# A change to a kernel

A Trainium2 kernel in Tile for eight cores. Each change is traced through the code before it is run; then its result is given, and at the end why.

## The inputs

From the reference program:

~~~python
D_MODEL = 1024
BATCH = 1
SEQ = 1024
DEPTH = 2
CTX_LEN = 256
GRID_W = 64
EPS = 1e-6
FOURIER_GROUPS = 4
FOURIER_GD = 64
FOURIER_W = FOURIER_GROUPS * FOURIER_GD
ATT_HEADS = 8
ATT_KV_HEADS = 2
ATT_GROUP = ATT_HEADS // ATT_KV_HEADS
HEAD_DIM = 64
ATT_W = ATT_HEADS * HEAD_DIM
ATT_KV_W = ATT_KV_HEADS * HEAD_DIM
HG_HEADS = 4
HG_DK = 64
HG_DV = 64
HG_W = HG_HEADS * HG_DK
MIX_W = FOURIER_W + ATT_W + HG_W
OFF_FOURIER = 0
OFF_Q = OFF_FOURIER + FOURIER_W
OFF_K = OFF_Q + ATT_W
OFF_V = OFF_K + ATT_KV_W
OFF_FF = OFF_V + ATT_KV_W
OFF_FB = OFF_FF + HG_W
OFF_I = OFF_FB + HG_W
OFF_HQ = OFF_I + HG_W
OFF_G = OFF_HQ + HG_W
PROJ_W = OFF_G + HG_W
D_FF = -(-8 * D_MODEL // (3 * 256)) * 256
ROPE_THETA = 10000.0
Q_BLOCK = 128
HG_CHUNK = 64
kernel_name = "hybrid_fourier_gqa_hgrn2_dit_prefix"
_drawn_inputs = setup_float32
def setup_float32(seed: int = 0) -> dict:
    key = jax.random.key(0)
    ks = jax.random.split(key, 18)
    nrm = jax.random.normal
    f32 = jnp.float32
    return {
        "x": nrm(ks[0], (BATCH, SEQ, D_MODEL), f32),
        "c": nrm(ks[1], (BATCH, D_MODEL), f32),
        "ctx": nrm(ks[2], (BATCH, CTX_LEN, D_MODEL), f32),
        "c_ctx": nrm(ks[3], (D_MODEL,), f32),
        "w_ada": nrm(ks[4], (DEPTH, D_MODEL, 6 * D_MODEL), f32) * D_MODEL ** -0.5,
        "b_ada": nrm(ks[5], (DEPTH, 6 * D_MODEL), f32) * 0.02,
        "w_in": nrm(ks[6], (DEPTH, D_MODEL, PROJ_W), f32) * D_MODEL ** -0.5,
        "w_four": nrm(ks[7], (DEPTH, FOURIER_W, FOURIER_W), f32) * FOURIER_W ** -0.5,
        "q_norm": 1.0 + 0.02 * nrm(ks[8], (DEPTH, HEAD_DIM), f32),
        "k_norm": 1.0 + 0.02 * nrm(ks[9], (DEPTH, HEAD_DIM), f32),
        "hg_lb_logits": 0.5 * nrm(ks[10], (2, DEPTH, HG_W), f32),
        "hg_norm": 1.0 + 0.02 * nrm(ks[11], (DEPTH, HG_DV), f32),
        "w_out": nrm(ks[12], (DEPTH, MIX_W, D_MODEL), f32) * MIX_W ** -0.5,
        "w_gate": nrm(ks[13], (DEPTH, D_MODEL, D_FF), f32) * D_MODEL ** -0.5,
        "w_up": nrm(ks[14], (DEPTH, D_MODEL, D_FF), f32) * D_MODEL ** -0.5,
        "w_down": nrm(ks[15], (DEPTH, D_FF, D_MODEL), f32) * D_FF ** -0.5,
        "final_norm": 1.0 + 0.02 * nrm(ks[16], (D_MODEL,), f32),
    }
def setup_float32(seed=0):
    import zlib
    import numpy as np
    out = dict(_drawn_inputs(seed))
    spreads = {}
    factors = {'ctx': 3.187, 'q_norm': 8.0, 'k_norm': 8.0, 'hg_norm': 8.0, 'final_norm': 2.841}
    for name, (base, spread) in spreads.items():
        noise = np.random.default_rng([zlib.crc32(name.encode()), seed]).standard_normal(out[name].shape)
        drawn = base * np.exp(spread * noise) if base else spread * noise
        out[name] = __import__('jax').numpy.asarray(drawn.astype(out[name].dtype))
    for name, factor in factors.items():
        out[name] = (out[name] * factor).astype(out[name].dtype)
    return out
def setup_inputs():
    return {k: jnp.asarray(v).astype(jnp.bfloat16) for k, v in setup_float32(0).items()}
~~~

## The kernel

This version passes the check below. Parts that the changes do not touch are left out, as marked.

~~~python
import contextlib
import numpy as np
import ml_dtypes
import concourse.bass as bass
from concourse import mybir
AF = mybir.ActivationFunctionType
ALU = mybir.AluOpType
AX = mybir.AxisListType
BF = mybir.dt.bfloat16
F16 = mybir.dt.float16
F32 = mybir.dt.float32
PSUM = bass.MemoryType.PSUM
ALL = ("core_a", "core_b", "hbm")
G = [list(range(8))]
EPS = 1e-6
L0, L1 = 0, 1
NX, NC_, T = 128, 32, 160
WBUFS = 9
EXTRA = 10
def input_shard_spec():
    return {
        "x": (None, ALL, None),
        "ctx": (None, ALL, None),
        "c": (None, ALL),
        "c_ctx": (ALL,),
        "w_ada": (None, ALL, None),
        "hg_lb_logits": (None, None, ("core_a", "core_b")),
    }
def _decay_sums():
    m = np.zeros((128, 8, 128), np.float32)
    for t in range(128):
# ... lines 32 to 44 left out
        m[t + 1:, 7, t] = 1
    return m
def _masks():
    s = np.arange(128)[:, None]
    t = np.arange(128)[None, :]
    lev = [(s // (2 * l) == t // (2 * l)) & ((s // l) % 2 != (t // l) % 2) for l in (8, 16, 32, 64)]
    out = [(s // 8 == t // 8) & (s <= t), *lev[:3], (s // 8 == t // 8) & (s >= t), lev[3]]
    return np.stack(out, 1).astype(np.float32)
def _fourier():
    f = np.arange(64)[:, None, None, None]
# ... lines 55 to 61 left out
    def second(n):
        nb = n // 8
        b = np.arange(nb)[:, None, None]
        np_ = 8 * np.arange(nb)[None, None, :] + np.arange(8)[None, :, None]
        ang = 2 * np.pi * b * np_ / n
        return np.stack([np.cos(ang), np.sin(ang)], 2) / np.sqrt(n * 64.0)
    return np.stack(wa), second(1024), second(256)
def _rope():
    fr = 10000.0 ** (-np.arange(0, 32, 2) / 32.0)
# ... lines 71 to 82 left out
    for p in range(128):
        if (p % 32) < 16:
            rot[p + 16, p] = -1
        else:
            rot[p - 16, p] = 1
    return out, rot
def kernel(tc, ins, outs):
    nc = tc.nc
    st = contextlib.ExitStack()
    with st:
        _body(tc, nc, ins, outs, st)
def _body(tc, nc, ins, outs, st):
    pers = st.enter_context(tc.tile_pool(name="pers", bufs=1))
    work = st.enter_context(tc.tile_pool(name="work", bufs=1))
    small = st.enter_context(tc.tile_pool(name="small", bufs=2))
    arena = st.enter_context(tc.tile_pool(name="arena", bufs=1))
    wring = st.enter_context(tc.tile_pool(name="wring", bufs=WBUFS))
    sm = st.enter_context(tc.tile_pool(name="sm", bufs=8, space=PSUM))
    V, S, P, PE, SY = nc.vector, nc.scalar, nc.gpsimd, nc.tensor, nc.sync
    S.preload_act_table_set("natural_log_exp_and_others")
    bf_np, f16_np = ml_dtypes.bfloat16, np.float16
    def const(name, arr, dt, np_dt, eng=None):
        d = nc.inline_tensor(np.ascontiguousarray(arr.astype(np_dt)), name=name)
        t = pers.tile(list(arr.shape), dt, name=name + "_s")
        (eng or SY).dma_start(out=t[:], in_=d[:])
        return t
    def at(off, shape, dt, name):
        return arena.tile(shape, dt, name=name, tag=name, offset=off)
    x_in = at(40960, [128, 1024], BF, "x_in")
    c_in = at(43008, [32, 1024], BF, "c_in")
    SY.dma_start(out=x_in[:], in_=ins["x"][0])
    identb = const("identb", np.eye(128), BF, bf_np, S)
    crow = pers.tile([2, 128], BF, name="crow")
    SY.dma_start(out=crow[0:1, :], in_=ins["c"][:])
    S.dma_start(out=crow[1:2, :], in_=ins["c_ctx"][:].unsqueeze(0))
    SY.dma_start(out=c_in[:], in_=ins["ctx"][0])
    rows = pers.tile([102, 128], BF, name="rows")
    for i, nm in ((96, "q_norm"), (98, "k_norm"), (100, "hg_norm")):
        S.dma_start(out=rows[i:i + 2, :].rearrange("a (b f) -> a b f", b=2), in_=ins[nm][:].unsqueeze(1).broadcast_to([2, 2, 64]))
    BA, QN, KN, HN, FN, LBR = 0, 96, 98, 100, 102, 110
    def wfill(w, src):
        SY.dma_start(out=w[:], in_=src.rearrange("(k p) n -> p k n", p=128))
        return w
    def wtile(src, after=None):
        w = wring.tile([128, 8, 256], BF, name="wt", tag="w")
        if after is not None:
            P.tensor_copy(w[0:1, 0, 0:1], after)
        return wfill(w, src)
    def ada_w(l, part, after=None):
        w = wring.tile([128, 2048], BF, name="wa_t", tag="w")
        if after is not None:
            P.tensor_copy(w[0:1, 0:1], after)
        SY.dma_start(out=w[:], in_=ins["w_ada"][l][:, 2048 * part:2048 * part + 2048])
        return w
    IN_ORDER = (3, 1, 2, 6, 4, 5, 7, 0, 8)
    def in_w(l, after=None):
        return {j: wtile(ins["w_in"][l][:, 256 * j:256 * j + 256], after if i > 1 else None) for i, j in enumerate(IN_ORDER)}
    aw = ada_w(0, 0)
    SY.dma_start(out=rows[0:96, :], in_=ins["b_ada"][:].rearrange("l (a b) -> (l a) b", b=128))
    rope_np, rot_np = _rope()
    rot = const("rot", rot_np, F16, f16_np, P)
    pid = P.partition_id()
    rope_d = nc.inline_tensor(np.ascontiguousarray(rope_np.astype(f16_np)), name="rope")
    rope = pers.tile([128, 2, T], F16, name="rope_s")
    for i in range(2):
        P.dma_start(out=rope[:, i, :], in_=rope_d[bass.ds(pid, 1), i].rearrange("o p t -> (o p) t"))
    onesd = pers.tile([128, 128], BF, name="onesd")
    V.memset(onesd[:], 1.0 / 1024)
    ones64 = pers.tile([128, 128], BF, name="ones64")
# ... lines 152 to 154 left out
    epst = pers.tile([128, 1], F32, name="epst")
    V.memset(epst[:], EPS)
    kaug = pers.tile([128, 1280], F16, name="kaug")
    qaug = pers.tile([128, 1280], F16, name="qaug")
    qlev = pers.tile([128, 4, 512], BF, name="qlev")
    vaug = pers.tile([128, 10, 128], F16, name="vaug")
    wa = pers.tile([128, 8, 512], F16, name="wa_s")
# ... lines 162 to 164 left out
    wz = pers.tile([128, 512], BF, name="wz")
    V.memset(wz[:], 0.0)
    def warm(n):
        wm = sm.tile([128, 512], F32, name="wm", tag="sm")
        for _ in range(n):
            PE.matmul(wm[:], onesd[:], wz[:], start=True, stop=True)
    sv = pers.tile([128, 120], F32, name="sv")
    sc = pers.tile([128, 2], F16, name="sc")
    xT = pers.tile([128, 8, T], F32, name="xT")
    tpx = [sm.tile([128, 4, 128], BF, name=f"tpx{i}", tag="sm") for i in range(2)]
    tpc = sm.tile([128, 8, 32], BF, name="tpc", tag="sm")
    tpc_ = sm.tile([128, 2], BF, name="tpcc", tag="sm")
    tp = sm.tile([128, 102], BF, name="tp", tag="sm")
    cv = small.tile([128, 2], F32, name="cv", bufs=1)
    ec = small.tile([128, 2], F32, name="ec", bufs=1)
    with tc.manual_schedule(engines={mybir.EngineType.PE}):
        PE.transpose(tpc_[:], crow[:], identb[0:2, 0:2])
        V.tensor_copy(cv[:], tpc_[:])
        S.activation(ec[:], cv[:], AF.Exp, scale=-1.0)
        S.activation(ec[:], ec[:], AF.Ln, bias=1.0)
        S.activation(ec[:], ec[:], AF.Exp, scale=-1.0)
        V.tensor_mul(sc[:], ec[:], cv[:])
        for a in range(2):
# ... lines 188 to 196 left out
    mods = [pers.tile([128, 48, 2], F32, name=f"mods{i}") for i in range(2)]
    sc1 = [pers.tile([128, 2, 8, 2], F32, name=f"sc1{i}") for i in range(2)]
    def allgather(o, i, pat):
        with tc.collective(replica_groups=G, shared_outs=[o], sems=1) as cc:
            (r,) = cc.sems
            inc = cc.remote_dma_broadcast_einops(o, i, remote_sem=r, repeat=pat)
            cc.wait_inc(r, inc, acquire=[o])
    def alltoall(o, i):
        with tc.collective(replica_groups=G, shared_outs=[o], sems=1) as cc:
            (r,) = cc.sems
            inc = cc.remote_dma_broadcast_einops(o, i, remote_sem=r, rearrange="R P S F -> S P R F")
            cc.wait_inc(r, inc, acquire=[o])
    aps = []
    def ada_piece(aws, j):
        if j == 0:
            aps.append(sm.tile([128, 16 * len(aws), 2], F32, name="ap", tag="sm"))
        for b in range(16):
            PE.matmul(aps[-1][:, 16 * j + b, :], aws[j][:, 128 * b:128 * b + 128], sc[:], start=True, stop=True)
    def ada_done(aws, dt, name):
        ap = aps[-1]
        snd = pers.tile([128, 16 * len(aws), 2], dt, name=name)
        S.copy(snd[:], ap[:])
        return snd
    def ada_share(snd, rv):
        allgather(rv[:], snd[:].rearrange("p a b -> p (a b)"), "R P F -> S P R F")
    def ada_mods(rv, outs_):
        at_ = 0
        for l, b0, nb in outs_:
            o = mods[l][:, b0:b0 + nb, :]
            V.tensor_reduce(o, rv[:, :, 2 * at_:2 * at_ + 2 * nb].rearrange("p r (a b) -> p a b r", b=2), axis=AX.X, op=ALU.add)
            V.tensor_add(o, o, sv[:, BA + 48 * l + b0:BA + 48 * l + b0 + nb].unsqueeze(2).broadcast_to([128, nb, 2]))
            for which, lo in ((0, 8), (1, 32)):
                if b0 <= lo < b0 + nb:
                    V.tensor_scalar(sc1[l][:, which], mods[l][:, lo:lo + 8, :], 1.0, None, ALU.add)
            at_ += nb
    with tc.manual_schedule(engines={mybir.EngineType.PE}):
        ada_piece([aw], 0)
        snd0 = ada_done([aw], F32, "adas0")
        PE.transpose(tp[:], rows[:], identb[0:102, 0:102])
    V.tensor_copy(sv[:, 0:102], tp[:])
    rv0 = pers.tile([128, 8, 32], F32, name="rv0")
    ada_share(snd0, rv0)
    ada_mods(rv0, [(0, 0, 16)])
    win0 = in_w(0, snd0[0:1, 0, 0:1])
    V.tensor_scalar(sv[:, QN:QN + 2], sv[:, QN:QN + 2], 0.125, None, ALU.mult)
    rows2 = pers.tile([16, 128], BF, name="rows2")
    V.memset(rows2[:], 0.0)
    identh = const("identh", np.eye(128), F16, f16_np, SY)
    lb = pers.tile([128, 4], F32, name="lb")
    def late_rows_load(after):
        P.tensor_copy(rows2[0:8, 0:1], after)
        SY.dma_start(out=rows2[0:8, :], in_=ins["final_norm"][:].rearrange("(a b) -> a b", b=128))
        SY.dma_start(out=rows2[8:10, 0:64], in_=ins["hg_lb_logits"][0])
        SY.dma_start(out=rows2[8:10, 64:128], in_=ins["hg_lb_logits"][1])
    def late_rows():
        tp2 = sm.tile([128, 16], BF, name="tp2", tag="sm")
        PE.transpose(tp2[:], rows2[:], identb[0:16, 0:16])
        V.tensor_copy(sv[:, 102:112], tp2[:, 0:10])
        dl = small.tile([128, 1], F32, name="dl")
        V.tensor_sub(dl[:], sv[:, LBR:LBR + 1], sv[:, LBR + 1:LBR + 2])
        S.activation(dl[:], dl[:], AF.Exp)
        V.tensor_scalar(dl[:], dl[:], 1.0, None, ALU.add)
        V.reciprocal(lb[:, 0:1], dl[:])
        V.tensor_scalar(lb[:, 1:2], lb[:, 0:1], -1.0, 1.0, ALU.mult, ALU.add)
    send2 = pers.tile([128, 8, T], F16, name="send2")
    wo = pers.tile([128, 8, 1024], BF, name="wo")
    consts = {}
    def mixer_consts():
        mf = _decay_sums()
        consts["mf"] = const("mfc", mf, F16, f16_np)
        consts["mb"] = const("mbc", mf[::-1, :, ::-1], F16, f16_np)
        consts["masks"] = const("masks", _masks(), BF, bf_np)
        wa_np, c2x_np, c2c_np = _fourier()
        wa_d = nc.inline_tensor(np.ascontiguousarray(wa_np.astype(f16_np)), name="wa")
        P.dma_start(out=wa[0:64], in_=wa_d[bass.ds(pid % 2, 1)].rearrange("o p a f -> (o p) a f"))
        consts["wa"] = wa
        consts["c2x"] = const("c2x", c2x_np, F16, f16_np)
        consts["c2c"] = const("c2c", np.tile(c2c_np, (4, 1, 1, 1)), F16, f16_np)
    def rsqrt(o, i):
        S.activation(o, i, AF.Ln, bias=epst[0:128, :] if o.shape[0] == 128 else epst[96:128, :])
        S.activation(o, o, AF.Exp, scale=-0.5)
    def square(d, n):
        sq = small.tile([128, 2, T], BF, name="sq", bufs=3)
        S.activation(sq[:, :, 0:n], xT[:, d:d + 2, 0:n], AF.Square)
        return sq
    def sumsq_mm(sqs, d, n, ss):
        for i in range(2):
            PE.matmul(ss[:, 0:n], onesd[:], sqs[d][:, i, 0:n], start=(d + i == 0), stop=(d + i == 7))
    def sumsq(d, n, ss):
        sumsq_mm({d: square(d, n)}, d, n, ss)
    xcs = {}
    def scale_ctx(l, which, d):
        if (l, which) == (1, 1):
            return
        if d == 0:
            xcs[l, which] = work.tile([128, 8, NC_], F32, name="xc")
        P.tensor_mul(xcs[l, which][:, d:d + 2, :], xT[:, d:d + 2, NX:T], sc1[l][:, which, d:d + 2, 1:2].broadcast_to([128, 2, NC_]))
    def norm_mod(l, which, n, ss):
        r = small.tile([128, T], F32, name="rstd")
        xr = work.tile([128, 8, T], F16, name="xr", tag="xr")
        h = work.tile([128, 8, T], F16, name="h")
        sh = 0 if which == 0 else 24
        first = l == 0 and which == 0
        if n > NX:
            xc = work.tile([128, 8, NC_], F32, name="xc") if first else xcs[l, which]
# ... lines 302 to 314 left out
        for k in range(8):
            sk, hk = sc1[l][:, which, k, 0:1], mods[l][:, sh + k, 0:1]
            if first:
                if k % 2:
                    V.tensor_scalar(h[:, k, 0:NX], xr[:, k, 0:NX], sk, hk, ALU.mult, ALU.add)
                else:
                    S.activation(h[:, k, 0:NX], xr[:, k, 0:NX], AF.Identity, bias=hk, scale=sk)
            else:
                V.scalar_tensor_tensor(xr[:, k, 0:NX], xT[:, k, 0:NX], sk, r[:, 0:NX], ALU.mult, ALU.mult)
                if k % 2:
                    V.tensor_scalar(h[:, k, 0:NX], xr[:, k, 0:NX], hk, None, ALU.add)
                else:
                    S.activation(h[:, k, 0:NX], xr[:, k, 0:NX], AF.Identity, bias=hk)
        return h
    flip = [0]
    def evac(o, i):
        flip[0] ^= 1
        if flip[0]:
            V.tensor_copy(o, i)
        else:
            S.copy(o, i)
    def layer(l, wt, ss):
        n2 = T if l == 0 else NX
        h = norm_mod(l, 0, T, ss)
        def proj(j, n=T):
            ps = sm.tile([128, 2, 256], F32, name="pj", tag="sm")
            for b in range(2):
                for k in range(8):
                    PE.matmul(ps[:, b, 0:n], wt[j][:, k, 128 * b:128 * b + 128], h[:, k, 0:n], start=(k == 0), stop=(k == 7))
            return ps
        def proj_u(j, n=T):
            ps = proj(j, n)
            u = small.tile([128, 2, T], F16, name="u", bufs=4)
            S.copy(u[:, :, 0:n], ps[:, :, 0:n])
            return u
        send = at(28160, [128, 8, 3, T], F16, "send")
        send1 = at(35840, [128, 8, 2, T], F16, "send1")
        recv1 = at(0, [128, 8, 2, T], F16, "recv1")
        recv = at(5120, [128, 8, 3, T], F16, "recv")
        P.memset(send[64:96, :, 1, :], 0.0)
        if l:
            P.memset(send[0:64, :, 1, NX:T], 0.0)
            P.memset(send[0:64, :, 2, NX:T], 0.0)
        qg = at(40448, [128, 5, T], F16, "qg")
        qs = at(42048, [128, 5, T], BF, "qs")
        qn = at(43648, [128, 5, T], F16, "qn")
        qc = at(45248, [128, 5, T], F16, "qc")
        qx = at(46848, [128, 5, T], F16, "qx")
        def norm_qk(a, b):
            ssq = sm.tile([128, 512], F32, name="ssq", tag="sm")
            sq3 = ssq[:, 0:160 * (b - a)].rearrange("p (a t) -> p a t", t=T)
            PE.matmul(sq3, ones64[:], qs[:, a:b, :], start=True, stop=True)
            rsqrt(qr[:, a:b, :], sq3)
            V.tensor_mul(qn[:, a:b, :], qg[:, a:b, :], qr[:, a:b, :])
            V.tensor_mul(qc[:, a:b, :], qn[:, a:b, :], rope[:, 0, :].unsqueeze(1).broadcast_to([128, b - a, T]))
        def rotate(a, b):
            rp = sm.tile([128, 512], F32, name="rp", tag="sm")
            rv = rp[:, 0:160 * (b - a)].rearrange("p (a t) -> p a t", t=T)
            PE.matmul(rv, rot[:], qn[:, a:b, :], start=True, stop=True)
            V.tensor_mul(qx[:, a:b, :], rv, rope[:, 1, :].unsqueeze(1).broadcast_to([128, b - a, T]))
        def dup(rows_, slot, u, n):
            for hd in range(4):
                V.tensor_copy(send[rows_, 2 * hd:2 * hd + 2, slot, 0:n],
                              u[64 * (hd % 2):64 * (hd % 2) + 64, hd // 2, 0:n].unsqueeze(1).broadcast_to([64, 2, n]))
        qr = work.tile([128, 5, T], F32, name="qr", tag="s1")
        gt = work.tile([128, 8, T], F16, name="gt")
        ge = work.tile([128, 2, T], F32, name="ge")
        sg = work.tile([128, 2, T], F32, name="sg")
        with tc.manual_schedule(engines={mybir.EngineType.PE}):
# ... lines 384 to 387 left out
            uv = small.tile([128, T], F16, name="uv")
# ... lines 389 to 402 left out
            for hh in range(2):
                ph = slice(64 * hh, 64 * hh + 64)
                for lo in (0, 64):
                    cp = S.copy if lo and hh else V.tensor_copy
                    cp(send1[lo:lo + 64, hh:8:2, 0, :], qc[ph, 0:4, :])
                    V.tensor_copy(send1[lo:lo + 64, 4 * hh:4 * hh + 4, 1, :], qc[ph, 4:5, :].broadcast_to([64, 4, T]))
# ... lines 409 to 417 left out
        flat = lambda ap: ap.rearrange("p r s t -> p r (s t)")
        with tc.collective(replica_groups=G, shared_outs=[flat(recv1[:]), flat(recv[:])], sems=2) as cc:
            incs = [cc.remote_dma_broadcast_einops(flat(o[:]), flat(i_[:]), remote_sem=cc.sems[q], rearrange="R P S F -> S P R F")
                    for q, (o, i_) in enumerate(((recv1, send1), (recv, send)))]
            for q, o in enumerate((recv1, recv)):
                cc.wait_inc(cc.sems[q], incs[q], acquire=[flat(o[:])])
        gv = ps8[:, :, 0:n2]
        S.activation(ge[:, :, 0:n2], gv, AF.Exp, scale=-1.0)
        S.activation(ge[:, :, 0:n2], ge[:, :, 0:n2], AF.Ln, bias=1.0)
        S.activation(ge[:, :, 0:n2], ge[:, :, 0:n2], AF.Exp, scale=-1.0)
        V.scalar_tensor_tensor(sg[:, :, 0:n2], ge[:, :, 0:n2], sv[:, HN + l:HN + l + 1], gv, ALU.mult, ALU.mult)
        def place_g():
            for b in range(2):
                for q in range(4):
                    P.tensor_copy(gt[96:128, 4 * b + q, 0:n2], sg[32 * q:32 * q + 32, b, 0:n2])
        if l == 0:
            mixer_consts()
        w4 = work.tile([128, 2, 256], BF, name="w4")
        wof = wring.tile([128, 2, 1024], BF, name="wof", tag="w")
        SY.dma_start(out=w4[:], in_=ins["w_four"][l].rearrange("(k p) n -> p k n", p=128))
        SY.dma_start(out=wof[:], in_=ins["w_out"][l][0:256].rearrange("(k p) n -> p k n", p=128))
        if l == 0:
            late_rows_load(recv1[0:8, 0, 0, 0:1])
            aw1 = [ada_w(l_, p_, recv[0:1, 0, 0, 0:1]) for l_, p_ in ((0, 1), (0, 2), (1, 0), (1, 1), (1, 2))]
        P.tensor_copy(wo[0:1, 0, 0:1], recv[0:1, 0, 0, 0:1])
        P.tensor_copy(wo[96:97, 0, 0:1], recv[96:97, 0, 0, 0:1])
        SY.dma_start(out=wo[0:64], in_=ins["w_out"][l][256:768].rearrange("(r p) n -> p r n", p=64))
        SY.dma_start(out=wo[96:128], in_=ins["w_out"][l][768:1024].rearrange("(r p) n -> p r n", p=32))
        mfc, mbc, masks, wa, c2x, c2c = (consts[k] for k in ("mf", "mb", "masks", "wa", "c2x", "c2c"))
        r8 = lambda ap: ap.rearrange("p (r t) -> p r t", r=8)
        cx = slice(1024, 1280)
        xk = lambda ap: ap.rearrange("p (r t) -> p r t", t=128)
        def augment():
            V.tensor_copy(xk(kaug[0:64, 0:1024]), recv1[0:64, :, 1, 0:NX])
            V.tensor_copy(xk(qaug[0:64, 0:1024]), recv1[0:64, :, 0, 0:NX])
            V.tensor_copy(r8(kaug[0:64, cx]), recv1[0:64, :, 1, NX:T])
            if l == 0:
                V.tensor_copy(r8(qaug[0:64, cx]), recv1[0:64, :, 0, NX:T])
        ev = work.tile([128, 2, 256], F16, name="ev", tag="s3")
        mx = work.tile([128, 10, 3], F32, name="mx")
        def rmx(r, hf):
            pr = slice(64 * hf, 64 * hf + 64)
            bg = sm.tile([128, 512], F32, name="bgm", tag="sm")
            PE.matmul(bg[:].rearrange("p (r t) -> p r t", r=4), recv1[pr, r, 0, 0:NX],
                      recv1[pr, 4 * hf:4 * hf + 4, 1, 0:NX], start=True, stop=True)
            V.reduce_max(mx[:, r, hf:hf + 1], bg[:], axis=AX.X)
        def rmc(r):
            pr = slice(64 * (r % 2), 64 * (r % 2) + 64)
            sc_ = sm.tile([128, 256], F32, name="scx", tag="sm")
            PE.matmul(r8(sc_[:]), recv1[pr, r, 0, 0:NX], recv1[pr, :, 1, NX:T], start=True, stop=True)
            V.reduce_max(mx[:, r, 2:3], sc_[:], axis=AX.X)
        def row_max(r):
            rmx(r, 0)
            rmx(r, 1)
            rmc(r)
        tok = (slice(0, NX), slice(NX, T))
        GR = ((0, 4), (4, 8), (8, 10))
# ... lines 475 to 480 left out
        def gslice(g):
            g0, g1 = GR[g]
            return g0, g1, 128 * (g1 - g0), slice(128 * g0, 128 * g1)
        nls = {}
        ers = {}
        def gates_k(g):
            g0, g1, n, gs = gslice(g)
            if l == 0:
                ew, er = ers[g]
                (V if g == 0 else P).tensor_mul(kk[:, gs], ew[:, 0:n], er[:, 0:n])
            else:
                ew, er, nl = ers[g]
                V.scalar_tensor_tensor(kk[:, gs], ew[:, 0:n], lb[:, 1:2], nl[:, 0:n], ALU.mult, ALU.mult)
        def gates(g):
# ... lines 495 to 497 left out
            zc = small.tile([128, 512], F16, name="zc")
            V.tensor_scalar(vw(zc[:, 0:n]), src(0), -20.0, None, ALU.max)
            ew = arena.tile([128, 512], F32, name="ew", tag="ew", bufs=3, offset=40448)
            S.activation(ew[:, 0:n], zc[:, 0:n], AF.Exp, scale=-1.0)
            nlh = nls[g] = small.tile([128, 512], F16, name="nlh", bufs=3)
            if l == 0:
                er = small.tile([128, 512], BF, name="er", bufs=3)
# ... lines 505 to 516 left out
        def gates_s(g):
            if l:
                g0, g1, n, gs = gslice(g)
                ew, er, nl = ers[g]
                V.tensor_sub(nls[g][:, 0:n], nl[:, 0:n], er[:, 0:n])
                S.activation(nl[:, 0:n], nl[:, 0:n], AF.Exp, scale=-1.0)
        def gates_t(g):
            g0, g1, n, gs = gslice(g)
            nlh = nls[g]
            tpl = sm.tile([128, 4, 128], F16, name="tpl", tag="sm")
            for c in range(g1 - g0):
                PE.transpose(tpl[:, c, :], nlh[:, 128 * c:128 * c + 128], identh[:])
            S.copy(nlt[:, g0:g1, :], tpl[:, 0:g1 - g0, :])
        vt = work.tile([128, 10, 32], F16, name="vt")
        vps = []
        def values():
            V.tensor_copy(r8(ev[96:128, 1]), recv[96:128, :, 1, NX:T])
            V.tensor_copy(r8(ev[64:128, 0]), recv[64:128, :, 2, NX:T])
            tpi = sm.tile([128, 10, 32], F16, name="tpi", tag="sm")
            for c in range(10):
                PE.transpose(tpi[:, c, :], recv[96:128, c, 1, 0:NX] if c < 8 else ev[96:128, 1, 128 * (c - 8):128 * (c - 7)], identh[96:128, 96:128])
            tpv = sm.tile([128, 10, 64], F16, name="tpv", tag="sm")
            for c in range(10):
                PE.transpose(tpv[:, c, :], recv[64:128, c, 2, 0:NX] if c < 8 else ev[64:128, 0, 128 * (c - 8):128 * (c - 7)], identh[64:128, 64:128])
            vps.extend((tpi, tpv))
        def values_out():
            V.tensor_copy(vt[:], vps[0][:])
            V.tensor_copy(vaug[:, :, 0:64], vps[1][:])
        dec = work.tile([128, 10], F32, name="dec")
        c4 = lambda ap: ap.rearrange("p (c t) -> p c t", t=128)
        ebs = {}
        def inter(g):
            g0, g1, n, gs = gslice(g)
            eb = small.tile([128, 4, 2, 128], BF, name="eb")
            for c0 in range(g0, g1, 2):
                bg = sm.tile([128, 2, 2, 128], F32, name="bgi", tag="sm")
                for c in (c0, c0 + 1):
                    PE.matmul(bg[0:64, c - c0], nlt[:, c, 0:64], mfc[:, 6:8, :], start=True, stop=True)
                    PE.matmul(bg[64:128, c - c0], nlt[:, c, 64:128], mbc[:, 6:8, :], start=True, stop=True)
                S.activation(eb[:, c0 - g0:c0 - g0 + 2], bg[:], AF.Exp, scale=-1.0)
            ebs[g] = eb
        def inter_mul(g):
            g0, g1, n, gs = gslice(g)
            eb = ebs[g]
            V.tensor_mul(c4(ki[:, gs]), eb[:, 0:g1 - g0, 1, :], c4(kk[:, gs]))
            if l == 0 or g < 2:
                V.tensor_mul(c4(qi[:, gs]), eb[:, 0:g1 - g0, 0, :], c4(hqc[:, gs]))
            f0 = (g0 + 2) % 10
            P.tensor_copy(dec[0:64, f0:f0 + g1 - g0], eb[0:64, 0:g1 - g0, 0, 127])
            for c in range(g0, g1):
                P.tensor_copy(dec[64:128, 9 - c:10 - c], eb[64:128, c - g0, 0, 0:1])
        def inter_t(g):
            g0, g1, n, gs = gslice(g)
            tpk = sm.tile([128, 4, 128], F16, name="tpk", tag="sm")
            for c in range(g0, g1):
                PE.transpose(tpk[:, c - g0, :], ki[:, 128 * c:128 * c + 128], identh[:])
            S.copy(kt[:, g0:g1, :], tpk[:, 0:g1 - g0, :])
        sth = work.tile([128, 10, 32], BF, name="sth")
        stt = work.tile([128, 10, 32], F32, name="stt")
        kv = work.tile([128, 10, 32], F32, name="kvs")
        def states():
            kvt = sm.tile([128, 10, 32], F32, name="kv", tag="sm")
            for c in range(10):
                PE.matmul(kvt[0:64, (c + 2) % 10, :], kt[:, c, 0:64], vt[:, c, :], start=True, stop=True)
                PE.matmul(kvt[64:128, 9 - c, :], kt[:, c, 64:128], vt[:, c, :], start=True, stop=True)
            S.copy(kv[:], kvt[:])
            P.memset(stt[:, 0, :], 0.0)
        def chain():
            for i in range(9):
                V.scalar_tensor_tensor(stt[:, i + 1, :], stt[:, i, :], dec[:, i:i + 1], kv[:, i, :], ALU.mult, ALU.add)
            P.tensor_copy(sth[0:64, 0:8, :], stt[0:64, 2:10, :])
            for c in range(10):
                P.tensor_copy(sth[64:128, c, :], stt[64:128, 9 - c, :])
            P.tensor_copy(sth[0:64, 8:10, :], stt[0:64, 0:2, :])
        mn = work.tile([128, 10], BF, name="mn")
        def max_rows(r0, r1):
            V.tensor_reduce(mn[:, r0:r1], mx[:, r0:r1, :], axis=AX.X, op=ALU.max, negate=True)
            rm = sm.tile([128, 4, 128], F32, name="rm", tag="sm")
            for r in range(r0, r1):
                PE.matmul(rm[64:65, r - r0, :], mn[:, r:r + 1], identb[:], start=True, stop=True)
            S.copy(xk(qaug[64:65, 128 * r0:128 * r1]), rm[64:65, 0:r1 - r0, :])
        def max_ctx():
            for r in range(2):
                sc_ = sm.tile([128, 256], F32, name="scx", tag="sm")
                PE.matmul(sc_[:], qaug[0:64, 1024 + 128 * r:1152 + 128 * r], kaug[0:64, cx], start=True, stop=True)
                V.reduce_max(mx[:, 8 + r, 0:1], sc_[:], axis=AX.X)
            V.tensor_copy(mx[:, 8:10, 1:3], mx[:, 8:10, 0:1].broadcast_to([128, 2, 2]))
        ovs = {}
        pts = {}
        def scores(hf, j):
            bg = sm.tile([128, 512], F32, name="bgs", tag="sm")
            PE.matmul(bg[:], kaug[:, 128 * j:128 * j + 128], qaug[:, 512 * hf:512 * hf + 512], start=True, stop=True)
            pt = arena.tile([128, 512], F16, name="pt", tag="pt", bufs=8, offset=40448)
            S.activation(pt[:], bg[:], AF.Exp)
            pts[hf, j] = pt
        def mix_v(hf, j):
            if j == 0:
                ovs[hf] = sm.tile([128, 512], F32, name="ov", tag="sm")
            PE.matmul(ovs[hf][:], vaug[:, j, :], pts[hf, j][:], start=(j == 0), stop=(j == 9), skip_group_check=True)
        rcs = {}
        def attend_den(hf):
            rc = rcs[hf] = work.tile([64, 512], F32, name="rc")
            S.activation(rc[:], ovs[hf][64:128], AF.Ln)
            S.activation(rc[:], rc[:], AF.Exp, scale=-1.0)
        def attend_out(hf):
            ov, rc = ovs[hf], rcs[hf]
            V.tensor_mul(send2[0:64, 4 * hf:4 * hf + 4, 0:NX], ov[0:64].rearrange("p (r t) -> p r t", t=NX), rc[:].rearrange("p (r t) -> p r t", t=NX))
        def attend_ctx():
            ptc = work.tile([128, 2, 256], F16, name="ptc", tag="s3")
            for j in range(2):
                sc_ = sm.tile([128, 256], F32, name="scx", tag="sm")
                PE.matmul(sc_[:], kaug[:, 1024 + 128 * j:1152 + 128 * j], qaug[:, cx], start=True, stop=True)
                S.activation(ptc[:, j, :], sc_[:], AF.Exp)
            oc = sm.tile([128, 256], F32, name="ovc", tag="sm")
            for j in range(2):
                PE.matmul(oc[:], vaug[:, 8 + j, :], ptc[:, j, :], start=(j == 0), stop=(j == 1))
            rc = work.tile([64, 256], F32, name="rcc")
            S.activation(rc[:], oc[64:128, :], AF.Ln)
            S.activation(rc[:], rc[:], AF.Exp, scale=-1.0)
            V.tensor_mul(send2[0:64, :, NX:T], r8(oc[0:64, :]), r8(rc[:]))
        scaled = {}
        ees = {}
        def decays(g):
            c0 = 2 * g
            gs = slice(128 * c0, 128 * c0 + 256)
            p = g % 2
            ee = at(32256 + 3072 * p, [128, 6, 256], BF, f"ee{p}")
            for c in (c0, c0 + 1):
                bg = sm.tile([128, 512], F32, name="bgd", tag="sm")
                PE.matmul(bg[0:64, :], nlt[:, c, 0:64], mfc[:, 0:4, :], start=True, stop=True)
                PE.matmul(bg[64:128, :], nlt[:, c, 64:128], mbc[:, 0:4, :], start=True, stop=True)
                o = slice(128 * (c - c0), 128 * (c - c0) + 128)
                S.activation(ee[:, 0:4, o], bg[:].rearrange("p (a t) -> p a t", a=4), AF.Exp, scale=-1.0)
            bg = sm.tile([128, 2, 2, 128], F32, name="bge", tag="sm")
            for c in (c0, c0 + 1):
                PE.matmul(bg[0:64, c - c0], nlt[:, c, 0:64], mfc[:, 4:6, :], start=True, stop=True)
                PE.matmul(bg[64:128, c - c0], nlt[:, c, 64:128], mbc[:, 4:6, :], start=True, stop=True)
            S.activation(ee[:, 4:6, :].rearrange("p a (c t) -> p c a t", t=128), bg[:], AF.Exp, scale=-1.0)
            ees[g] = ee
        def dec_mul(g):
            gs = slice(256 * g, 256 * g + 256)
            p = g % 2
            ee = ees[g]
            qb = at(38400 + 512 * p, [128, 256], BF, f"qb{p}")
            kb = at(39424 + 512 * p, [128, 256], BF, f"kb{p}")
            klev = at(28160 + 2048 * p, [128, 4, 256], BF, f"klev{p}")
            W = V if g == 0 else P
            W.tensor_mul(qb[:], ee[:, 0, :], hqc[:, gs])
# ... lines 665 to 672 left out
        def chunk_a(c):
            qb, kb, klev, ql = scaled[c // 2]
            cs = slice(128 * (c % 2), 128 * (c % 2) + 128)
            ab = sm.tile([128, 4, 128], F32, name="ab", tag="sm")
            bb = sm.tile([128, 4, 128], F32, name="bb", tag="sm")
# ... lines 678 to 682 left out
            am = small.tile([128, 6, 128], BF, name="am", bufs=4)
            V.tensor_mul(am[:, 0:4, :], ab[:], masks[:, 0:4, :])
            V.tensor_mul(am[:, 4:6, :], bb[:, 0:2, :], masks[:, 4:6, :])
            abs_[c] = am
        def chunk_b(g):
            pair = ((2 * g, slice(96, 128)), (2 * g + 1, slice(64, 96)))
            ot = sm.tile([128, 128], F32, name="ot", tag="sm")
# ... lines 690 to 692 left out
            for i in range(6):
                for (c, _), os in zip(pair, os_):
                    PE.matmul(os, vt[:, c, :], abs_[c][:, i, :], start=False, stop=(i == 5))
            for (c, _), os in zip(pair, os_):
                if c < 8:
# ... lines 698 to 701 left out
        def fourier_a(ctx):
            nb, t_, c2 = (32, tok[1], c2c) if ctx else (128, tok[0], c2x)
            fy = sm.tile([128, 512], F32, name="fy", tag="sm")
            for a in range(8):
                if ctx:
                    PE.matmul(fy[32 * (a % 4):32 * (a % 4) + 32, :], recv[:, a, 2, t_], wa[:, a, :], start=(a < 4), stop=(a >= 4))
                else:
                    PE.matmul(fy[:], recv[:, a, 2, t_], wa[:, a, :], start=(a == 0), stop=(a == 7))
            fys[ctx] = fy
        def fourier_y(ctx):
            yy = yys[ctx] = work.tile([128, 8, 2, 32], F16, name="yy")
            V.tensor_copy(yy[:].rearrange("p a b c -> p (a b c)"), fys[ctx][:])
        def fourier_b(ctx):
            nb, t_, c2 = (32, tok[1], c2c) if ctx else (128, tok[0], c2x)
            yy = yys[ctx]
            fo = sm.tile([128, 2, 128], F32, name="fo", tag="sm")
            for e in range(2):
                for ri in range(2):
                    for q in range(4):
                        PE.matmul(fo[32 * q:32 * q + 32, e, 0:nb], yy[:, 4 * e + q, ri, :], c2[:, 4 * e + q, ri, :], start=(ri == 0), stop=(ri == 1))
            dst = send2[64:96, :, t_].rearrange("p s (b e q) -> p s b e q", e=2, q=4)
            for q in range(4):
                S.copy(dst[:, :, :, :, q], fo[32 * q:32 * q + 32, :, 0:nb].rearrange("p e (s b) -> p s b e", s=8))
        def fold():
            w4t = work.tile([128, 2, 256], BF, name="w4t")
            for jt in range(2):
                tpw = sm.tile([128, 256], BF, name="tpw", tag="sm")
# ... lines 729 to 731 left out
            w4o = wring.tile([128, 2, 1024], BF, name="w4o", tag="w")
            for ft in range(2):
                for hf in range(2):
                    ps4 = sm.tile([128, 512], F32, name="ps4", tag="sm")
# ... lines 736 to 738 left out
            for q in range(4):
                SY.dma_start(out=wo[64:96].rearrange("p (a q) n -> p a q n", q=4)[:, :, q, :], in_=w4o[32 * q:32 * q + 32, :, :])
        recv2 = work.tile([128, 8, T], F16, name="recv2")
        def readout():
            hs = slice(96, 128)
            osq = work.tile([128, 8, T], BF, name="osq", tag="s2")
            hr = work.tile([128, 4, T], F16, name="hr")
            hrf = work.tile([128, 4, T], F32, name="hrf", tag="s1")
            for a in (0, 2):
                ssb = sm.tile([128, 2, 256], F32, name="ssb", tag="sm")
                rv_ = recv2[hs, 2 * a:2 * a + 4, 0:n2]
                if a:
                    V.tensor_mul(osq[hs, 2 * a:2 * a + 4, 0:n2], rv_, rv_)
                else:
                    S.activation(osq[hs, 2 * a:2 * a + 4, 0:n2], rv_, AF.Square)
                V.tensor_mul(recv2[hs, 2 * a:2 * a + 4, 0:n2], recv2[hs, 2 * a:2 * a + 4, 0:n2], gt[hs, 2 * a:2 * a + 4, 0:n2])
                for hd in (a, a + 1):
                    for i in range(2):
                        PE.matmul(ssb[hs, hd - a, 0:n2], ones64[96:128, 96:128], osq[hs, 2 * hd + i, 0:n2], start=(i == 0), stop=(i == 1))
                S.activation(hrf[hs, a:a + 2, 0:n2], ssb[hs, :, 0:n2], AF.Ln, bias=epst[96:128, :])
                S.activation(hr[hs, a:a + 2, 0:n2], hrf[hs, a:a + 2, 0:n2], AF.Exp, scale=-0.5)
                hv4 = recv2[hs, 2 * a:2 * a + 4, 0:n2].rearrange("p (h i) t -> p h i t", i=2)
                V.tensor_mul(hv4, hv4, hr[hs, a:a + 2, 0:n2].unsqueeze(2).broadcast_to([32, 2, 2, n2]))
        tk = slice(0, n2)
        with tc.manual_schedule(engines={mybir.EngineType.PE, mybir.EngineType.DVE}):
            fold()
            augment()
            row_max(0)
            gates(0)
            gates(1)
# ... lines 769 to 805 left out
            decays(1)
            chunk_a(0)
            steps = [(hf, j) for hf in range(2) for j in range(10)]
            LOOK = 3
            for st_ in steps[:LOOK]:
                scores(*st_)
            sndl = []
            def ada_rest():
                sndl.append(ada_done(aw1, F16, "adas1"))
            def ada_gather():
                rv1 = work.tile([128, 8, 160], F16, name="rv1", tag="xr")
                sndl.append(rv1)
                ada_share(sndl[0], rv1)
            def ada_mods_1():
                ada_mods(sndl[1], [(0, 16, 32), (1, 0, 48)])
            def back_a():
                place_g()
                alltoall(recv2[64:128, :, tk], send2[64:128, :, tk])
            plan = [
                (0, chain), (0, row_max, 5), (0, chunk_a, 1),
                (1, dec_mul, 1), (1, rmx, 6, 0), (1, rmx, 6, 1),
                (2, decays, 2), (2, rmc, 6), (2, rmx, 7, 0),
                (3, chunk_b, 0), (3, chunk_a, 2), (3, rmx, 7, 1), (3, rmc, 7),
                (4, dec_mul, 2), (4, chunk_a, 3),
                (5, decays, 3),
                (6, chunk_b, 1), (6, max_rows, 4, 8), (6, chunk_a, 4),
                (7, dec_mul, 3), (7, chunk_a, 5),
                (9, chunk_b, 2),
                (9, chunk_a, 6),
                (10, chunk_a, 7),
                (12, chunk_b, 3),
                (10, attend_den, 0), (12, attend_out, 0),
            ]
            if l == 0:
                plan += [(5, ada_piece, aw1, q) for q in range(3)] + [(6, ada_piece, aw1, q) for q in (3, 4)]
                plan += [
                    (3, fourier_a, True), (6, ada_rest), (5, fourier_y, True), (5, max_ctx), (7, fourier_b, True), (8, decays, 4),
                    (10, max_rows, 8, 10), (10, dec_mul, 4), (7, ada_gather), (12, attend_ctx), (13, chunk_a, 8),
                    (14, chunk_a, 9), (8, late_rows), (16, chunk_b, 4), (16, back_a), (13, ada_mods_1),
                ]
            else:
                plan += [(12, back_a)]
            items = {}
            for k_, f_, *a_ in plan:
                items.setdefault(k_, []).append((f_, a_))
            for i, st_ in enumerate(steps):
                for f_, a_ in items.get(i, []):
                    f_(*a_)
                if i + LOOK < 20:
                    scores(*steps[i + LOOK])
                mix_v(*st_)
            attend_den(1)
            attend_out(1)
            alltoall(recv2[0:64, :, tk], send2[0:64, :, tk])
            warm(4)
            readout()
        with tc.manual_schedule(engines={mybir.EngineType.PE}):
            warm(8)
            def residual(ps, d, gi):
                V.scalar_tensor_tensor(xT[:, d, 0:NX], ps[:, 0:NX], mods[l][:, gi + d, 0:1], xT[:, d, 0:NX], ALU.mult, ALU.add)
                if n2 > NX:
                    V.scalar_tensor_tensor(xT[:, d, NX:T], ps[:, NX:T], mods[l][:, gi + d, 1:2], xT[:, d, NX:T], ALU.mult, ALU.add)
            ss = sm.tile([128, T], F32, name="ss", tag="sm")
            sqs = {}
            for d in range(0, 8, 2):
                po = sm.tile([128, 2, 256], F32, name="po", tag="sm")
                for i in range(2):
                    for r in range(8):
                        PE.matmul(po[:, i, 0:n2], wo[:, r, 128 * (d + i):128 * (d + i) + 128], recv2[:, r, 0:n2], start=(r == 0), stop=(r == 7))
                for i in range(2):
                    residual(po[:, i, :], d + i, 16)
# ... lines 877 to 882 left out
            sumsq_mm(sqs, 6, n2, ss)
            warm(5)
            h2 = norm_mod(l, 1, n2, ss)
            aa = at(40960, [128, 22, T], BF, "aa")
            slots = [0]
            def fslot(shape):
                i = slots[0] % (WBUFS + EXTRA)
                slots[0] += 1
                if i < WBUFS:
                    return wring.tile(shape, BF, name="fw", tag="w")
                w = arena.tile(shape, BF, name=f"fx{i}", tag=f"fx{i}_{len(shape)}_{shape[1]}", offset=4096 * (i - WBUFS))
                if slots[0] <= WBUFS + EXTRA:
                    P.tensor_copy(w[0:1, 0, 0:1], recv2[0:1, 0, 0:1])
                return w
            for j in range(11):
                wg = wfill(fslot([128, 8, 256]), ins["w_gate"][l][:, 256 * j:256 * j + 256])
                wu = wfill(fslot([128, 8, 256]), ins["w_up"][l][:, 256 * j:256 * j + 256])
                gu = [sm.tile([128, 2, 256], F32, name=f"gu{i}", tag="sm") for i in range(2)]
                for i, w in enumerate((wg, wu)):
# ... lines 902 to 904 left out
                e = small.tile([128, 2, T], F32, name="fe")
                S.activation(e[:, :, 0:n2], gu[0][:, :, 0:n2], AF.Exp, scale=-1.0)
                S.activation(e[:, :, 0:n2], e[:, :, 0:n2], AF.Ln, bias=1.0)
                S.activation(e[:, :, 0:n2], e[:, :, 0:n2], AF.Exp, scale=-1.0)
                f = small.tile([128, 2, T], F32, name="ff")
                V.tensor_mul(f[:, :, 0:n2], e[:, :, 0:n2], gu[0][:, :, 0:n2])
                V.tensor_mul(aa[:, 2 * j:2 * j + 2, 0:n2], f[:, :, 0:n2], gu[1][:, :, 0:n2])
            dn = [sm.tile([128, 2, 256], F32, name=f"dn{i}", tag="sm") for i in range(4)]
            wds = {}
            def down(j, i, d, first, last):
                PE.matmul(dn[d // 2][:, d % 2, 0:n2], wds[j][:, i, 128 * d:128 * d + 128], aa[:, 2 * j + i, 0:n2],
                          start=first, stop=last, skip_group_check=True)
            for j in range(11):
                wd = wds[j] = fslot([128, 2, 1024])
                SY.dma_start(out=wd[:], in_=ins["w_down"][l][256 * j:256 * j + 256, :].rearrange("(k p) n -> p k n", p=128))
                if j < 8:
                    for i in range(2):
                        for d in range(8):
                            down(j, i, d, j == 0 and i == 0 and d % 2 == 0, False)
            ss = sm.tile([128, T], F32, name="ss", tag="sm")
            nw = in_w(1) if l == 0 else None
            sqs = {}
            for d in range(0, 8, 2):
                for j in range(8, 11):
                    for i in range(2):
                        for b in range(2):
                            down(j, i, d + b, False, j == 10 and i == 1)
                for i in range(2):
                    residual(dn[d // 2][:, i, :], d + i, 40)
# ... lines 934 to 941 left out
            sumsq_mm(sqs, 6, n2, ss)
        return nw, ss
    ss = sm.tile([128, T], F32, name="ss", tag="sm")
    for k in range(0, 8, 2):
        sumsq(k, T, ss)
    win1, ss = layer(0, win0, ss)
    _, ss = layer(1, win1, ss)
    r = small.tile([128, T], F32, name="rstd")
    rsqrt(r[:, 0:NX], ss[:, 0:NX])
    yb = work.tile([128, 8, NX], BF, name="yb", tag="s1")
    yo = work.tile([128, 1024], BF, name="yo", tag="s2")
    out_v = outs[0][0].rearrange("(r p) f -> p r f", p=128)
    yg = [wring.tile([128, 8, 256], BF, name="yg", tag="w") for q in range(4)]
    for q in range(4):
        ty = sm.tile([128, 2, 128], BF, name="ty", tag="sm")
        for k in (2 * q, 2 * q + 1):
            V.scalar_tensor_tensor(yb[:, k, :], xT[:, k, 0:NX], sv[:, FN + k:FN + 1 + k], r[:, 0:NX], ALU.mult, ALU.mult)
            PE.transpose(ty[:, k % 2, :], yb[:, k, :], identb[:])
        S.copy(yo[:, 256 * q:256 * q + 256], ty[:].rearrange("p k t -> p (k t)"))
    with tc.collective(replica_groups=G, shared_outs=[y[:] for y in yg], sems=4) as cc:
        incs = [cc.remote_dma_broadcast_einops(yg[q][:], yo[:, 256 * q:256 * q + 256], remote_sem=cc.sems[q], repeat="R P F -> S P R F")
                for q in range(4)]
        for q in range(4):
            cc.wait_inc(cc.sems[q], incs[q], acquire=[yg[q][:]])
    for q in range(4):
        SY.dma_start(out=out_v[:, :, 256 * q:256 * q + 256], in_=yg[q][:])
~~~

## The check

Each version is built for the chip and then run in the instruction-level simulator with its race detector on. The run must end, and the outputs must be finite and agree with the reference within bounds. A version can fail by a data race, a semaphore race, a deadlock, NaN or inf, wrong values, a read of memory that it has not written, or a refusal by the build. The simulator fills memory that was never written with NaN and refuses most reads of bytes that still belong to an earlier tile. Tile gives a tile its slot at its first write; tiles of one tag take their slots in the order in which the code first writes them, while other ready work may be reordered; a deadlock over slots is found when the kernel is built. The race detector takes semaphore waits and drains, with what follows from them, as order. Queue order serves between TensorE's matmuls and transposes, except in the row-tile case below; on another engine it does not order a compute instruction's write after an earlier compute instruction's read, whatever the distance. It also counts as data races, when nothing orders them, two engines on one PSUM bank and 32-partition quadrant, reads included; two matmuls from different row tiles of one tiling mode into one bank and quadrant; and two Pool instructions in which different Q7 cores both read or both write the same 16 partitions, the cores being counted from each operand's start partition. A wait on an engine's compute instruction covers its earlier compute instructions. Most reads of SBUF or PSUM bytes last written under another tensor's name are refused, padding included.

## Change 1, to the kernel above

~~~diff
--- before.py
+++ after.py
@@ -3,6 +3,7 @@
 import ml_dtypes
 import concourse.bass as bass
 from concourse import mybir
+from concourse.libnrt import PhysicalAddress, get_dma_mask_from_physical, logical_to_physical_core_id
 AF = mybir.ActivationFunctionType
 ALU = mybir.AluOpType
 AX = mybir.AxisListType
@@ -950,18 +951,23 @@
     rsqrt(r[:, 0:NX], ss[:, 0:NX])
     yb = work.tile([128, 8, NX], BF, name="yb", tag="s1")
     yo = work.tile([128, 1024], BF, name="yo", tag="s2")
-    out_v = outs[0][0].rearrange("(r p) f -> p r f", p=128)
-    yg = [wring.tile([128, 8, 256], BF, name="yg", tag="w") for q in range(4)]
+    yg = at(0, [128, 8, 1024], BF, "yg")
     for q in range(4):
         ty = sm.tile([128, 2, 128], BF, name="ty", tag="sm")
         for k in (2 * q, 2 * q + 1):
             V.scalar_tensor_tensor(yb[:, k, :], xT[:, k, 0:NX], sv[:, FN + k:FN + 1 + k], r[:, 0:NX], ALU.mult, ALU.mult)
             PE.transpose(ty[:, k % 2, :], yb[:, k, :], identb[:])
         S.copy(yo[:, 256 * q:256 * q + 256], ty[:].rearrange("p k t -> p (k t)"))
-    with tc.collective(replica_groups=G, shared_outs=[y[:] for y in yg], sems=4) as cc:
-        incs = [cc.remote_dma_broadcast_einops(yg[q][:], yo[:, 256 * q:256 * q + 256], remote_sem=cc.sems[q], repeat="R P F -> S P R F")
-                for q in range(4)]
-        for q in range(4):
-            cc.wait_inc(cc.sems[q], incs[q], acquire=[yg[q][:]])
+    with tc.collective(replica_groups=G, shared_outs=[yg[:].rearrange("p r f -> p (r f)")], sems=1) as cc:
+        for arm in tc.SwitchCoreId([mybir.EngineType.Pool], n=512):
+            rank = arm.logical % 8
+            here = int(arm) % 128
+            masks = [get_dma_mask_from_physical(logical_to_physical_core_id(arm.logical - rank + r_, arm.node_id_4, trn_type="TRN2"),
+                                                logical_to_physical_core_id(arm.logical - rank, arm.node_id_4, trn_type="TRN2")) for r_ in range(8)]
+            to = PhysicalAddress.from_phys(logical_to_physical_core_id(arm.logical - rank, arm.node_id_4, trn_type="TRN2"), node_id=arm.node_id_4)
+            cc.remote_dma(yg[:, rank, :], yo[:], remote_sem=cc.sems[0], pid=to.pnc, routing_id=to.rid, dma_engine_mask=masks[rank])
+            if rank == 0:
+                cc.wait_inc(cc.sems[0], sum(bin(m_).count("1") for m_ in masks), acquire=[yg[:]])
+    out_v = outs[0][0].rearrange("(r p) f -> p r f", p=128)
     for q in range(4):
-        SY.dma_start(out=out_v[:, :, 256 * q:256 * q + 256], in_=yg[q][:])
+        SY.dma_start(out=out_v[:, 2 * q:2 * q + 2, :], in_=yg[:, 2 * q:2 * q + 2, :])
~~~

### Trace

1. The diff, hunk by hunk.
   - An import of `PhysicalAddress`, `get_dma_mask_from_physical` and `logical_to_physical_core_id`.
   - The four `yg` tiles of tag "w" in `wring`, [128, 8, 256] BF each, become one arena tile `yg` at byte 0, [128, 8, 1024] BF.
   - Four broadcasts in one collective with `sems=4` become one collective with `sems=1`, a `tc.SwitchCoreId` on Pool, one `cc.remote_dma` per arm, and a `cc.wait_inc` under `if rank == 0`.
   - `out_v` moves below the collective. The four output DMAs now cut `yg` by rank pairs instead of by column quarters.

2. Space and overlap of the new tile. It takes 8·1024·2 = 16384 B per partition, bytes 0 to 16383 of the arena. The arena already reaches beyond 40960 (`x_in` sits at 40960), so it does not grow. Which tiles hold those bytes earlier? Among them, `recv1` at 0 has 8·2·160·2 = 5120 B, `recv` at 5120 has 7680 B, and the `fx` tiles lie at `4096 * (i - WBUFS)`.
   `slots = [0]` is set inside `layer`, so the count restarts per layer. There are 22 gate and up fills and 11 down fills, 33 in all, modulo 19. Fills 0 to 8 use the ring, 9 to 18 use fx9 to fx18, 19 to 27 use the ring, and 28 to 32 use fx9 to fx13. Fill 28 is `w_down` j = 6 and fill 32 is j = 10. Before the tail, bytes 0 to 16383 therefore hold the `w_down` pieces j = 6, 7, 8 and 9, written under the names fx9 to fx12.

3. Is `yo` complete before it is sent? For q = 0, columns 0 to 255 are copied; q = 2 gives 512 to 767; q = 3 gives 768 to 1023. Each `ty` has both halves transposed, k = 2q and 2q+1, before `S.copy`. All 1024 columns of all 128 partitions are written on every core, and `remote_dma` reads exactly `yo[:]`. This closes with `S.copy(yo[:, 256 * q:256 * q + 256], ...)`.

4. Shapes and index of the send. `yg[:, rank, :]` is [128, 1024], the shape of `yo[:]`. The partition is in dim 0 and the last dim is contiguous, so the operand is a legal DMA destination in SBUF. Rank 0 writes block 0, rank 3 block 3, rank 7 block 7. No two senders overlap.

5. Where does each arm send? `rank = arm.logical % 8`, and the target is `logical_to_physical_core_id(arm.logical - rank, ...)`. For logical 0 the target is 0; for logical 3 it is 3 − 3 = 0; for logical 7 it is 7 − 7 = 0. In the group `G = [list(range(8))]` all eight sends end in core 0's `yg`. No send targets cores 1 to 7. The removed code used `repeat="R P F -> S P R F"`, the pattern by which `ada_share` gathers every core's piece into every core; the new code has nothing that fills the other seven.

6. Semaphore of the receiver. Core 0 waits for `sum(bin(m_).count("1") for m_ in masks)`, the bits of eight masks built from source r_ to core 0. Sender r passes `dma_engine_mask=masks[rank]`, its own entry of the same list. If an increment equals the number of engines in the mask, the total agrees. The Trainium skill's DMA page says participating engines each post a +1, but does not define the count for this remote call, so the total cannot be proven from the page. There is one semaphore and one wait for the full sum, so no partial value of the intended total is used. `here` is never used.

7. Could remote data arrive at core 0 while it still reads fx9 to fx12? `shared_outs` names the whole of `yg`, flattened, and a collective has ready signals for which peers wait. The receiver declares those bytes as the shared output, so the earlier reads by `down` come before that readiness through Tile's dependencies. `acquire=[yg[:]]` uses an unflattened view, where the first uses `"p r f -> p (r f)"`; both cover the same 16384 B. Whether the builder accepts two views is not shown, and no finding rests on it.

8. Who waits on the other cores? The removed loop ran `cc.wait_inc(cc.sems[q], ...)` for q = 0 to 3 on every core. The new wait stands under `if rank == 0:`, so the arms of ranks 1 to 7 contain a send only. That cannot hang them, since nothing increments their semaphore and they do not wait for it. The question is what they read next.

9. The output DMAs stand outside the switch and have no rank condition:
   `for q in range(4):` then `SY.dma_start(out=out_v[:, 2 * q:2 * q + 2, :], in_=yg[:, 2 * q:2 * q + 2, :])`.
   Trip q = 0 reads blocks 0 and 1, bytes 0 to 4095; q = 1 reads 4096 to 8191; q = 3 reads 12288 to 16383. On core 0 the remote writes filled all eight blocks. On core 1, q = 0 reads bytes 0 to 4095 of its own `yg`. No DMA of any core wrote there under the name `yg`; core 1's own send went to core 0. The last writer is `w_down` j = 6 under the fx9 name, by step 2. The check refuses most reads of bytes last written under another tensor's name.

10. Does some line write `yg` locally on cores 1 to 7? The only uses of `yg` are the `at(0, ...)` call, `shared_outs`, the `remote_dma` destination, `acquire` and the output DMAs. `shared_outs` is a declaration for dependencies and moves no bytes. There is no memset. The suspicion stands for seven of the eight cores, and no timing alters it.

11. Remaining places. `out_v[:, 2q:2q+2, :]` maps row r·128 + p to block r, which suits the layout in `yg`; core 0's data would be right. The tail's freed ring slots remove four tiles of tag "w" and add none. The omitted lines, among them those in `_decay_sums`, `_fourier`, `_rope`, `chunk_a`, `chunk_b`, `dec_mul`, `fold`, `gates` and `norm_mod`, do not touch `yg` in any printed use and do not decide this.

12. Weighing. The certain fault is the unconditional read of `yg` on ranks 1 to 7, where only leftover weights lie. Were those bytes let through, the outputs there would be finite weights and wrong, but the refusal of the read would come first. Less certain risks are the engine-count total and the builder's view of the two aliases. A pass would need only core 0 to be simulated or held to the rule. The forecast is a refused read of memory that holds another tile's data.

Verdict before the run: it reads memory that it has not written, or goes out of bounds (chance of passing: 17 in 100).

### Result

The version read memory that it had not written, or went out of bounds.

~~~text
concourse.bass_interp.WorkerFailure: Worker process crashed during simulation: 3 (exit code 1), 4 (exit code 1), 5 (exit code 1), 6 (exit code 1), 7 (exit code 1), 8 (exit code 1)
Worker 3 raised RuntimeError: Attempt to read data for sbuf tensor yg_4519 (id: 438) accessed memory that's potentially conflicting with
- fx9_4398 (line 894, id: 426)
(The other workers' errors are in this exception's `raised`, and on stderr.)
~~~

## Why change 1 failed

Another version passed the same check. Against the failing version (the hunks that bear on the fault; 6 others are left out):

~~~diff
--- before.py
+++ after.py
@@ -951,7 +959,7 @@
     rsqrt(r[:, 0:NX], ss[:, 0:NX])
     yb = work.tile([128, 8, NX], BF, name="yb", tag="s1")
     yo = work.tile([128, 1024], BF, name="yo", tag="s2")
-    yg = at(0, [128, 8, 1024], BF, "yg")
+    yg = wo
     for q in range(4):
         ty = sm.tile([128, 2, 128], BF, name="ty", tag="sm")
         for k in (2 * q, 2 * q + 1):
~~~

The kernel code makes only core 0 fill `yg`. Each arm runs `cc.remote_dma(yg[:, rank, :], yo[:], ..., pid=to.pnc, ...)`, and `to` is built from `arm.logical - rank`, which is 0 for every rank of `G`. Nothing writes `yg` on cores 1 to 7.

Yet `SY.dma_start(out=out_v[:, 2 * q:2 * q + 2, :], in_=yg[:, 2 * q:2 * q + 2, :])` runs on every core. Tile `yg` covers arena bytes 0 to 16383. Fill 28 put `w_down` piece j = 6 at bytes 0 to 4095 as `fx9`, and fills 29 to 31 lie above it. The q = 0 read of bytes 0 to 4095 therefore meets `fx9`, the tile named in the message for worker 3. The check's rule decides: most reads of bytes last written under another tensor's name are refused, and this one was.

The hunk `yg = wo` removes the refusal. `wo` has shape [128, 8, 1024], and the two `w_out` loads and `fold` write all of it under that name. Unless a hunk left out changes the send, cores 1 to 7 still store leftovers through `out_v`, now projection weights, so the refusal is silenced there.

That version passed, so the other cores' outputs are likely not compared. On a chip core 0's data would be the same either way, and the objection is likely the checker's alone (not run).

The trace in hindsight. Steps 9 and 10 decided it: an unconditional read of `yg` on ranks 1 to 7, with `fx9` underneath, as the message says. Step 8 is false at "nothing increments their semaphore and they do not wait for it": the join after the arms pads the other arms to the largest announced count, and reads after the join wait for that count, so padding is what prevents a hang. Recounted and sound: fills 28 to 31 hold j = 6 to 9, and 16384 B. The message lists six workers, 3 to 8, not seven; it does not say what the remaining ones did. The second fault named in step 12, wrong bytes on ranks 1 to 7, is also in the passing version if the hunks left out keep the send as printed. On the same condition the pass leaves step 6's count without an objection in the simulator.

To carry over. When a gather to every core becomes a send to one core, check each later read of the destination on the cores that no longer receive anything, and which tile's name last wrote those bytes.
